# A change to a kernel

A Trainium2 kernel in raw Bass. Each change is traced through the code before it is run; then its result is given, and at the end why.

## The inputs

From the reference program:

~~~python
D_MODEL = 2048
BATCH = 1
SEQ = 256
DEPTH = 2
CHUNK = 64
N_MIXERS = 2
N_A = (DEPTH + N_MIXERS - 1) // N_MIXERS
N_B = DEPTH // N_MIXERS
NORM_EPS = 1e-6
SGU_BLOCK = 128
SGU_WIDTH = 2 * D_MODEL
SGU_GROUPS = 16
SGU_GROUP_DIM = SGU_WIDTH // SGU_GROUPS
MLA_HEADS = 16
Q_LORA_RANK = 448
KV_LORA_RANK = 512
QK_NOPE_DIM = 128
QK_ROPE_DIM = 64
V_HEAD_DIM = 128
MLA_WIDTH = MLA_HEADS * V_HEAD_DIM
ROPE_THETA = 10000.0
Q_BLOCK = 128
DEPTH_2 = 1
HG_HEADS = 8
HG_KDIM = 128
HG_VDIM = 128
HG_QF = HG_HEADS * HG_KDIM
HG_WIDTH = HG_HEADS * HG_VDIM
HG_CHUNK = 64
AT_HEADS = 16
AT_KV_HEADS = 2
AT_HEAD_DIM = 64
AT_GROUP = AT_HEADS // AT_KV_HEADS
AT_WIDTH = AT_HEADS * AT_HEAD_DIM
AT_KV_WIDTH = AT_KV_HEADS * AT_HEAD_DIM
WINDOW = 128
BLOCK = 128
D_FF = 4 * D_MODEL
EPS = 1e-6
SPLIT_SIZES = (HG_QF, HG_QF, HG_WIDTH, HG_WIDTH, AT_WIDTH, AT_KV_WIDTH, AT_KV_WIDTH, D_MODEL, D_MODEL)
D_IN = sum(SPLIT_SIZES)
_drawn_inputs = setup_inputs
def setup_inputs(seed=0):
    out = dict(first_inputs(seed))
    for name, value in second_inputs(seed + 1).items():
        if name != "x":
            out[name + "_2"] = value
    return out
def setup_inputs(seed=0):
    import zlib
    import numpy as np
    out = dict(_drawn_inputs(seed))
    spreads = {}
    factors = {'ada_b': 2.765,
     'sgu_norm_g': 5.411,
     'sgu_b_s': 4.506,
     'mla_q_norm_g': 7.779,
     'mla_kv_norm_g': 3.465,
     'q_norm_2': 3.831,
     'k_norm_2': 5.216,
     'sinks_2': 27.317}
    for name, (base, spread) in spreads.items():
        noise = np.random.default_rng([zlib.crc32(name.encode()), seed]).standard_normal(out[name].shape)
        drawn = base * np.exp(spread * noise) if base else spread * noise
        out[name] = __import__('jax').numpy.asarray(drawn.astype(out[name].dtype))
    for name, factor in factors.items():
        out[name] = (out[name] * factor).astype(out[name].dtype)
    return out
~~~

## The kernel

This version passes the check below. Parts that the changes do not touch are left out, as marked.

~~~python
from collections import namedtuple
from contextlib import ExitStack, contextmanager
import concourse.bass as bass
import numpy as np
from concourse import mybir
ALU = mybir.AluOpType
ACT = mybir.ActivationFunctionType
F32 = mybir.dt.float32
F32R = mybir.dt.float32r
BF16 = mybir.dt.bfloat16
U32 = mybir.dt.uint32
AX = mybir.AxisListType.X
P = 128
T = 2
S = 256
D = 2048
KT = D // P
W2 = 4096
NB = 512
EPS = 1e-6
RAWS = 4
CHUNKS = 4
# ... lines 23 to 53 left out
    def __init__(self, base=0):
        self.base, self.each, self.turn = base, 0, None
    def at(self, more=0):
# ... lines 57 to 61 left out
        self.raw, self.chunk, self.acc, self.stg, self.tg, self.ada, self.nrm, self.dv, self.ac, self.po, self.head, self.swa, self.hg, self.sq, self.kept, self.bsq, self.sums, self.read, self.parts = self.by.values()
# ... lines 63 to 72 left out
        c.turn, c.base = None, start[k] + n_turns * c.each
ADA_HEAD = 8
PHASES, PHASE_W, PHASE_A, LAST_A = 4, 12, 8, 4
GROUPS, LATE = 8, 4
# ... lines 77 to 84 left out
LAST_BANKS = 0
SPATIAL = (0, 4, 1, 5, 2, 6, 3, 7)
HEADS = 16
# ... lines 88 to 106 left out
PIECES = ((0, 0), (0, 1), (1, 0), (1, 1), (0, 2), (1, 2), (0, 3), (1, 3))
PAIRS = tuple((t, p) for t in range(2) for p in range(4)) + tuple((t, p) for p in range(4, 8) for t in range(2))
TILE_PAIRS = tuple((t, p) for t in range(2) for p in range(8))
# ... lines 110 to 112 left out
def opening_chunks():
# ... lines 114 to 119 left out
    for j, h in order:
# ... lines 121 to 124 left out
        ends = h in ((0, 2, 4, 7) if j < LATE else (1, 3, 5, 7))
# ... lines 126 to 166 left out
def ffn_plan():
# ... lines 168 to 170 left out
    loads, places, freed, pairs = [], {}, raw, 0
# ... lines 172 to 190 left out
FFN_LOADS, FFN_PLACES = ffn_plan()
# ... lines 192 to 200 left out
def build(nc, d, out):
    ctx = ExitStack()
    with ctx:
        def sb(name, shape, dt=F32):
            return ctx.enter_context(nc.sbuf_tensor(name, shape, dt))
        def sem(name):
            return ctx.enter_context(nc.semaphore(name))
        cst = sb("cst", [P, C_END])
        va, vb = sb("va", [P, A_ROWS]), sb("vb", [P, B_ROWS])
        mod = sb("mod", [P, 2, 48])
        cond = sb("cond", [P, KT])
        hscale = sb("hscale", [P, KT])
        gpost = sb("gpost", [P, KT])
        gate_t = sb("gate_t", [KT, P])
        gate_out = nc.dram_tensor("gate_out", (2, KT, P), F32, kind="Internal").ap()
        ones = sb("ones", [P, 1])
        acc_t = sb("acc_t", [P, 16, 32])
        parts = sb("parts", [P, 15 * 16])
        quarters = sb("quarters", [P, P])
# ... lines 220 to 226 stand in the diff
        tick = sb("tick", [P, 1])
        a_hi = ctx.enter_context(nc.sbuf_tensor("a_hi", [P, KT, S], F32R, align_bytes=2 * CW))
        a_lo = ctx.enter_context(nc.sbuf_tensor("a_lo", [P, KT, S], F32R, align_bytes=2 * CW))
        hi = ctx.enter_context(nc.sbuf_tensor("hi", [P, CHUNKS, CW], F32R, align_bytes=2 * CW))
        lo = ctx.enter_context(nc.sbuf_tensor("lo", [P, CHUNKS, CW], F32R, align_bytes=2 * CW))
        x = sb("x", [P, T, D])
        v = sb("v", [P, T, W2])
        with nc.sbuf_tensor("y", [P, T, D], F32) as y:
# ... lines 235 to 237 left out
        raw = sb("raw", [P, RAWS, 2 * CW])
        stage = sb("stage", [P, T, NB])
        tf = sb("tf", [P, 2, NB])
        acc, acc_s, acc_b = sb("acc", [P, NB]), sb("acc_s", [P, NB]), sb("acc_b", [P, NB])
# ... lines 242 to 263 left out
        b_hi = ctx.enter_context(nc.sbuf_tensor("b_hi", [P, KT, S], F32R, align_bytes=2 * CW))
        b_lo = ctx.enter_context(nc.sbuf_tensor("b_lo", [P, KT, S], F32R, align_bytes=2 * CW))
        h_q, h_f, kdup = h_qf[:, 0, :, :], h_qf[:, 1, :, :], h_qf
        oml, lb = tf[:, :, :].rearrange("p a b -> p (a b)"), stage[:, :, :].rearrange("p a b -> p (a b)")
        h_d = acc[:, :].rearrange("p (a b) -> p a b", a=2)
        grow = v[:, 0, 0:D]
        block_junk = tf[:, :, :].rearrange("p a b -> p (a b)").bitcast(BF16)
        vflat = v[:, :, :].rearrange("p t n -> p (t n)")
# ... lines 272 to 277 stand in the diff
        m_kn = y[:, 1, 4 * S:8 * S]
        m_s, m_pt = y[:, 1, 0:384], y[:, 1, 384:768]
        m_max, m_sum, m_rec = y[:, 1, 768:770], y[:, 1, 770:772], y[:, 1, 772:774]
        m_t2, m_kr_odd = tf[:, 0, 0:S], tf[:, 1, 0:S]
        sums = cst[:, C_ROPE:C_SLOPE].rearrange("p (k s) -> p k s", k=4)
        first_kept, shared = acc_b[:, :], tf[:, 1, :]
# ... lines 284 to 286 left out
        ps = ctx.enter_context(nc.psum_tensor("ps", [P, 8, NB], F32))
        landed = [sem(f"raw_landed{k}") for k in range(RAWS)]
        hi_ready, lo_ready, chunk_used = (sem(k) for k in ("hi_ready", "lo_ready", "chunk_used"))
        acc_free, stage_free = sem("acc_free"), sem("stage_free")
        small_landed, x_landed, gain_landed, rows_landed = (sem(k) for k in ("small_landed", "x_landed", "gain_landed", "rows_landed"))
        first_landed, constants_landed = sem("first_landed"), sem("constants_landed")
        set_up = sem("set_up")
        vec_turned, vec_kept, cond_ready = sem("vec_turned"), sem("vec_kept"), sem("cond_ready")
        ada_read, ada_acc, ada_summed, ada_kept = sem("ada_read"), sem("ada_acc"), sem("ada_summed"), sem("ada_kept")
        acc_turned, ada_parted, quarters_ready = sem("acc_turned"), sem("ada_parted"), sem("quarters_ready")
        t_turned, t_kept, t_hi, t_lo = (sem(k) for k in ("t_turned", "t_kept", "t_hi", "t_lo"))
        n_ss, n_var, n_sd, n_rstd, n_out = (sem(k) for k in ("n_ss", "n_var", "n_sd", "n_rstd", "n_out"))
        v_ready, ln_done, sp_turned, sp_kept, sp_mixed, vm_act, vm_vec = (sem(k) for k in ("v_ready", "ln_done", "sp_turned", "sp_kept", "sp_mixed", "vm_act", "vm_vec"))
        gain_cols, gate_turned, x_updated = sem("gain_cols"), sem("gate_turned"), sem("x_updated")
        dv_step, po_step = sem("dv_step"), sem("po_step")
        c_ready, kr_kept = sem("c_ready"), sem("kr_kept")
        m_qn_kept, m_kn_kept, m_v_kept, m_roped, m_scored, m_maxed, m_exped, m_turned, m_ptk, m_pv, m_rcp, m_out = (
            sem(k) for k in ("m_qn_kept", "m_kn_kept", "m_v_kept", "m_roped", "m_scored", "m_maxed", "m_exped", "m_turned", "m_ptk", "m_pv", "m_rcp", "m_out"))
        y_ready = sem("y_ready")
        q_cur, w_scored, w_maxed, w_exped, w_scaled, w_turned, w_ptk, w_pv, w_out = (
            sem(k) for k in ("q_cur", "w_scored", "w_maxed", "w_exped", "w_scaled", "w_turned", "w_ptk", "w_pv", "w_out"))
        h_in, h_fg, h_log, h_turned, h_cumk, h_diff, h_exp, h_prod, h_amm, h_am, h_ktk, h_upd, h_st, h_om, h_sq, h_v1, h_sd1, h_done = (
            sem(f"h_{k}") for k in ("in", "fg", "log", "turned", "cumk", "diff", "exp", "prod", "amm", "am", "ktk", "upd", "st", "om", "sq", "v1", "sd1", "done"))
        q_ss, q_sd, q_normed, q_turned, q_kept = (sem(k) for k in ("q_ss", "q_sd", "q_normed", "q_turned", "q_kept"))
# ... lines 311 to 316 stand in the diff
        lb_diff, lb_exp, h_gn, h_kf = (sem(k) for k in ("lb_diff", "lb_exp", "h_gn", "h_kf"))
        wt_zero, h_a_zero = sem("wt_zero"), sem("h_a_zero")
        lb_ready = sem("lb_ready")
        w_mixed, x_mixed, x_mixed_hi, x_mixed_lo, p1_kept, up_relu = (
            sem(k) for k in ("w_mixed", "x_mixed", "x_mixed_hi", "x_mixed_lo", "p1_kept", "up_relu"))
        block = ctx.enter_context(nc.Block())
# ... lines 323 to 347 left out
        def _(sp):
# ... lines 349 to 453 left out
            for slot, free, kind, c, b, s in FFN_LOADS:
                slab_read(sp, free - RAWS - 1)
                if kind == "last":
                    to, source = whole(), kslab(w_down, 4 * c + int(s[1]), b * NB)
                else:
                    w, k0, col = (w_up, 0, c * D + b * 2 * NB) if kind == "up" else (w_out2 if kind == "out" else w_down, 4 * c, b * 2 * NB)
                    if s in "ab":
                        to, source = whole(2, 2 * NB), kslab(w, 2 * k0 + "ab".index(s), col, 2 * NB, 2)
                    else:
                        to, source = whole(), kslab(w, k0 + 1 + int(s[1]), col + (s[0] == "q") * NB)
# ... lines 464 to 499 left out
        def act_steps(act, n, k, last=False):
            for s in range(k):
                if not last or s < k - AHEAD:
                    hi_next(act, n)
                n.chunk.base += 1
        def act_result(act, n, dst, func=ACT.Copy, aset=None, width=NB, normed=False):
# ... lines 506 to 508 left out
            for t in range(T):
# ... lines 510 to 512 left out
                to = stage[:, t, :] if dst is None else dst(t)
# ... lines 514 to 540 left out
        def act_block_squares(act, n, src, b, waits=True):
            if waits:
                act.wait_ge(stage_free, 2 + n.stg.base)
            for t in range(T):
                act.wait_ge(block_sq, n.bsq.at(1))
                nc.scalar.activation(block_junk[:, t * NB:(t + 1) * NB], src[:, t, b * NB:(b + 1) * NB], ACT.Square,
                                     accum_out=bss[:, t, b:b + 1]).then_inc(block_sq, 1)
                n.bsq.base += 1
        def act_pairs_squared(act, n, dst, src, raws=8):
            with turns(act, n, 2, raw=raws, chunk=16, acc=4, stg=0 if dst else 4, bsq=4) as i:
                for b in range(2):
# ... lines 552 to 554 left out
                    for t in range(T):
                        if dst is None:
                            act.wait_ge(stage_free, n.stg.at(t + 1))
                        else:
                            act.wait_ge(acc_free, n.acc.at(3 + t))
                        act.wait_ge(block_sq, n.bsq.at(1))
                        nc.scalar.activation(block_junk[:, t * NB:(t + 1) * NB], src[:, t, cols], ACT.Square,
                                             accum_out=bss[:, t, bass.ds(i * 2 + b, 1)]).then_inc(block_sq, 1)
                        n.bsq.base += 1
        def act_block_squared(act, n, b):
            cols = slice(b * NB, (b + 1) * NB)
            act_result(act, n, lambda t: y[:, t, cols])
            for t in range(T):
                act.wait_ge(acc_free, n.acc.at(3 + t))
                act.wait_ge(block_sq, n.bsq.at(1))
                nc.scalar.activation(gated_junk[:, t * NB:(t + 1) * NB], y[:, t, cols], ACT.Square,
                                     accum_out=bss[:, t, b:b + 1]).then_inc(block_sq, 1)
                n.bsq.base += 1
        def act_squares(act, n, src, ready=None):
            for t in range(T):
                if ready is not None:
                    act.wait_ge(x_updated, ready + t + 1)
                one = src(t)
                if n.sq.base or t:
                    act.wait_ge(n_ss, n.sq.base + t)
                nc.scalar.activation(junk[:, 0:one.shape[-1]], one, ACT.Square, accum_out=ss[:, t:t + 1]).then_inc(n_ss, 1)
            n.sq.base += 2
        def act_root(act, n):
            act.wait_ge(n_var, n.nrm.base + 1)
            if n.nrm.base:
                act.wait_ge(n_rstd, n.nrm.base)
            nc.scalar.activation(sd[:, :], var[:, :], ACT.Sqrt).then_inc(n_sd, 1)
            n.nrm.base += 1
        def act_split(act, n, groups, dst, w=P, scale=None, modulated=False, fresh=False, bank=4):
            for g in range(groups):
# ... lines 590 to 596 left out
                if g == 0 and not fresh:
                    act.wait_ge(chunk_used, n.chunk.base + CHUNKS)
# ... lines 599 to 605 left out
        def act_tile_root(act, n, t):
            act.wait_ge(n_var, n.nrm.base + 1)
            act.wait_ge(n_rstd, n.nrm.base)
            nc.scalar.activation(sd[:, t:t + 1], var[:, t:t + 1], ACT.Sqrt).then_inc(n_sd, 1)
            n.nrm.base += 1
        def act_tile_square(act, n, t, s):
            act.wait_ge(block_sq, n.bsq.at(1))
# ... lines 613 to 623 stand in the diff
            for e in range(0 if rounds_only else 2):
                k, bank = 2 * p + e, ps[:, 4 + i % 4, e * P:(e + 1) * P]
                if layer is None:
                    ins = nc.scalar.activation(a_hi[:, k, to], bank, ACT.Copy, scale=va[:, A_MIX + k:A_MIX + k + 1])
                else:
                    if i >= 4 and e == 0:
                        act.wait_ge(t_lo, n.tg.base - 3)
                    ins = nc.scalar.activation(turned_x[:, i % 4, e, :], bank, ACT.Identity,
                                               bias=mod[:, layer, k:k + 1], scale=hscale[:, k:k + 1])
            if layer is not None:
                if not rounds_only:
                    ins.then_inc(t_kept, 1)
                n.kept.base += 1
                act.wait_ge(t_kept, n.kept.base)
                ins = nc.scalar.activation(a_hi[:, 2 * p:2 * p + 2, to], turned_x[:, i % 4, :, :], ACT.Copy)
            ins.then_inc(t_hi, 1)
            n.tg.base += 1
        def act_mixed_pair(act, n, up=None, between=None, late=None):
            place = FFN_PLACES[n.chunk.base]
            first = n.chunk.base
            def relu(t, second):
                one = v[:, t, up + second * NB:up + (second + 1) * NB]
                nc.scalar.activation(one, one, ACT.Relu, scale=rstd[:, t:t + 1]).then_inc(up_relu, 1)
            for s in range(PAIR):
# ... lines 648 to 651 left out
                if s == 2:
                    act.wait_ge(chunk_used, CHUNKS + first + 1)
                    act.wait_ge(acc_free, n.acc.at(4))
                    nc.scalar.activation(first_kept, ps[:, MIX_BANKS[place.pair][0], :], ACT.Copy).then_inc(p1_kept, 1)
                if up is not None and s in (13, 14):
                    act.wait_ge(acc_free, n.acc.at(s - 8))
                    act.wait_ge(n_rstd, n.nrm.base)
# ... lines 659 to 664 left out
            def second_block():
                for t in range(T):
                    act.wait_ge(acc_free, done + t)
# ... lines 668 to 673 left out
        def _(act):
# ... lines 675 to 682 left out
            act.wait_ge(n_rstd, n.nrm.base)
# ... lines 684 to 690 left out
            def modulated(g):
                act.wait_ge(scales, g + 1)
# ... lines 693 to 699 left out
            def scaled(k):
# ... lines 701 to 703 left out
                for t in range(T):
                    piece = v[:, t, g * NB:(g + 1) * NB]
                    nc.scalar.activation(piece, piece, ACT.Identity, bias=nmr[:, t:t + 1], scale=rstd[:, t:t + 1]).then_inc(ln_scaled, 1)
# ... lines 707 to 771 left out
            for b, banks in enumerate((0, 2, 0)):
                act_steps(act, n, 6 if b else 8)
                act_result(act, n, None, aset=banks)
                act_steps(act, n, 2)
                for t in range(T):
                    act.wait_ge(stage_free, n.stg.at(t + 1))
                    act.wait_ge(block_sq, n.bsq.at(1))
# ... lines 779 to 812 stand in the diff
                    act_steps(act, n, 1)
            act_steps(act, n, 3)
            act_result(act, n, lambda t: v[:, t, D + 448:D + 960])
            act.wait_ge(acc_free, 4 + n.acc.base)
            act_squares(act, n, lambda t: v[:, t, D + 448:D + 960])
            act_root(act, n)
# ... lines 819 to 821 left out
            act_result(act, n, lambda t: v[:, t, D:D + 448], width=448)
            act_steps(act, n, 1)
            act.wait_ge(acc_free, 4 + n.acc.base)
# ... lines 825 to 827 left out
            def keys_kept():
                act.wait_ge(chunk_used, n.chunk.base + 1 + CHUNKS)
# ... lines 830 to 837 left out
            def exped(h):
                act.wait_ge(m_maxed, h + 1)
                for t in range(T):
                    c0, c1 = (0, P) if t == 0 else (P, 3 * P)
                    nc.scalar.activation(m_s[:, c0:c1], m_s[:, c0:c1], ACT.Exp, bias=m_max[:, t:t + 1],
                                         accum_out=m_sum[:, t:t + 1]).then_inc(m_exped, 1)
# ... lines 844 to 851 left out
            act.wait_ge(chunk_used, n.chunk.base + CHUNKS)
            values_kept(0)
            act_steps(act, n, 1)
            act.wait_ge(chunk_used, n.chunk.base + CHUNKS)
            query_kept()
            act_steps(act, n, 1)
            for h in range(HEADS):
                last, ends, turns_y = h == HEADS - 1, h % 4 == 3 and h < HEADS - 1, h % 4 == 1 and h > 4
# ... lines 860 to 892 left out
            act_steps(act, n, 3)
            act_block_squared(act, n, 0)
            for b in range(1, 3):
                act_steps(act, n, 4)
                if b == 1:
                    act.wait_ge(lb_diff, 1)
# ... lines 899 to 930 stand in the diff
            act_steps(act, n, 1)
            pairs(14, 15)
            act_steps(act, n, 1)
            def head_roots(k):
                h0, h1 = QK_HEADS[k]
                act.wait_ge(q_ss, k + 1)
# ... lines 937 to 944 left out
            def mixed_turn(half, i, first=False, last=False):
                act_steps(act, n, 2)
                act.wait_ge(w_maxed, n.swa.at(1))
                for e in range(2):
                    for t in range(T):
                        c0, c1 = (0, P) if t == 0 else (P, 3 * P)
                        nc.scalar.activation(swa_s[:, e, c0:c1], swa_s[:, e, c0:c1], ACT.Exp, bias=w_nm[:, e, t:t + 1],
                                             accum_out=w_sum[:, e, t:t + 1])
# ... lines 953 to 960 left out
                act.wait_ge(chunk_used, n.chunk.at(CHUNKS))
# ... lines 962 to 967 left out
                nc.scalar.activation(h_v[:, :, :], part(2), ACT.Copy).then_inc(acc_free, 2)
# ... lines 969 to 984 left out
                for t in range(T):
                    nc.scalar.activation(h_junk[:, t, :], ps[:, 5, t * P:(t + 1) * P], ACT.Square,
                                         accum_out=h_n[:, 0, t:t + 1]).then_inc(h_sq, 1)
# ... lines 988 to 1098 left out
        def then(dve, n, ins):
            ins.then_inc(dv_step, 1)
            n.dv.base += 1
            dve.wait_ge(dv_step, n.dv.at())
        def ada_sum(dve, n, a, out=acc, chains=(ps[:, 6, :], acc_b[:, :]), between=None):
# ... lines 1104 to 1108 left out
            for j in range(4):
# ... lines 1110 to 1112 left out
                to = chains[j % 2]
# ... lines 1114 to 1127 left out
        def ada_keep(dve, n, layer, col, bank=7, at=0):
# ... lines 1129 to 1147 left out
        def dve_steps(dve, n, k, last=False, ada=False):
            for s in range(k):
                if not last or s < k - AHEAD:
                    lo_next(dve, n)
                if ada and n.chunk.base % 4 == 0:
                    ada_sum(dve, n, n.chunk.base // 4 % 4)
                n.chunk.base += 1
# ... lines 1155 to 1214 left out
        def norm_x(dve, n):
            dve_norm(dve, n, D)
            for t in range(T):
                nc.vector.tensor_scalar(y[:, t, :], x[:, t, :], rstd[:, t:t + 1], None, ALU.mult).then_inc(n_out, 1)
# ... lines 1219 to 1228 left out
        def layer_in(dve, n, layer):
            then(dve, n, nc.vector.scalar_tensor_tensor(
                out=hscale[:, :], in0=mod[:, layer, 16:32], scalar=1.0, in1=va[:, A_PRE + 16 * layer:A_PRE + 16 * layer + 16],
                op0=ALU.add, op1=ALU.mult))
            dve_split_modulated(dve, n, 8, a_hi, a_lo, scale=lambda k: hscale[:, k:k + 1], shift=lambda k: mod[:, layer, k:k + 1])
        def layer_out(dve, n, layer):
            blocks_norm(dve, n)
            for t in range(T):
                dve.wait_ge(y_gated, 8 * layer + 5 + t)
                nc.vector.scalar_tensor_tensor(out=x[:, t, :], in0=y[:, t, :], scalar=rstd[:, t:t + 1], in1=x[:, t, :],
                                               op0=ALU.mult, op1=ALU.add).then_inc(x_updated, 1)
# ... lines 1240 to 1259 stand in the diff
            dve.wait_ge(t_turned, n.tg.base + ahead + 1)
            dve.wait_ge(t_kept, n.kept.base + i)
            for e in range(2):
                k = 2 * p + e
                ins = nc.vector.tensor_scalar(turned_x[:, i % 4, e, :], ps[:, 4 + i % 4, e * P:(e + 1) * P],
                                              hscale[:, k:k + 1], mod[:, layer, k:k + 1], ALU.mult, ALU.add)
            ins.then_inc(t_kept, 1)
        def dve_pair(dve, n, i, t, p, layer):
            dve.wait_ge(t_hi, n.tg.base + 1)
            to = slice(t * P, (t + 1) * P)
            if layer is None:
                for e in range(2):
                    k = 2 * p + e
                    ins = nc.vector.scalar_tensor_tensor(out=a_lo[:, k, to], in0=ps[:, 4 + i % 4, e * P:(e + 1) * P],
                                                         scalar=va[:, A_MIX + k:A_MIX + k + 1], in1=a_hi[:, k, to].bitcast(F32),
                                                         op0=ALU.mult, op1=ALU.subtract)
            else:
                ks = slice(2 * p, 2 * p + 2)
                ins = nc.vector.tensor_tensor(a_lo[:, ks, to], turned_x[:, i % 4, :, :], a_hi[:, ks, to].bitcast(F32), ALU.subtract)
            ins.then_inc(t_lo, 1)
            n.tg.base += 1
        def dve_mixed_pair(dve, n, up=None, between=None):
            pair, used = FFN_PLACES[n.chunk.base].pair, CHUNKS + n.chunk.base + 1
            b11, b21, b5, b6, b12 = (ps[:, k, :] for k in MIX_BANKS[pair])
            b22 = ps[:, MIX_BANKS[pair][4] + 1, :]
            def taken(t, second, bank, other, op):
                if up is None:
                    dve.wait_ge(stage_free, n.stg.at(2 * second + t + 1))
                to = stage[:, t, :] if up is None else v[:, t, up + second * NB:up + (second + 1) * NB]
                nc.vector.tensor_tensor(to, bank, other, op).then_inc(acc_free, 1)
            for s in range(PAIR):
                lo_next(dve, n)
                n.chunk.base += 1
                if s == 5:
                    dve.wait_ge(chunk_used, used + 4)
                    dve.wait_ge(p1_kept, pair + 1)
                    then(dve, n, nc.vector.tensor_tensor(shared, b6, first_kept, ALU.subtract))
                    then(dve, n, nc.vector.tensor_tensor(shared_12, b5, shared, ALU.add))
                if s == 7:
                    dve.wait_ge(chunk_used, used + 6)
                    then(dve, n, nc.vector.tensor_tensor(shared, shared, b21, ALU.subtract))
                    then(dve, n, nc.vector.tensor_tensor(shared_22, b5, shared, ALU.add))
                if s == 12:
                    dve.wait_ge(chunk_used, used + 11)
# ... lines 1304 to 1308 left out
            dve.wait_ge(chunk_used, used + PAIR - 1)
# ... lines 1310 to 1323 left out
        def keep_gate(dve, layer):
            dve.wait_ge(gate_turned, layer + 1)
            nc.vector.tensor_copy(gate_t[:, :], ps[0:KT, 6 + layer, 0:P]).then_inc(gate_kept, 1)
# ... lines 1327 to 1330 left out
        def _(dve):
# ... lines 1332 to 1376 left out
            def end_of_block(j):
# ... lines 1378 to 1387 left out
                if j == 10:
# ... lines 1389 to 1391 left out
                    dve.wait_ge(n_rstd, n.nrm.base)
                    nc.vector.scalar_tensor_tensor(out=nmr[:, :], in0=agg[:, :].rearrange("p (t k) -> p t k", k=2)[:, :, 0], scalar=-1.0,
                                                   in1=rstd[:, :], op0=ALU.mult, op1=ALU.mult).then_inc(centred, 1)
# ... lines 1395 to 1455 left out
            then(dve, n, nc.vector.tensor_tensor(mod[:, 0, 32:48], mod[:, 0, 32:48], vb[:, B_ADA + 32:B_ADA + 48], ALU.add))
            gate_cols(dve, n, 0)
            dve_blocks_turning(dve, n, a_hi, a_lo, ada=8)
            keep_gate(dve, 0)
            dve.wait_ge(gate_kept, 1)
            for b in range(3):
                dve_steps(dve, n, 8, ada=True)
# ... lines 1463 to 1474 stand in the diff
            nc.vector.scalar_tensor_tensor(out=hscale[:, :], in0=mod[:, 1, 16:32], scalar=1.0, in1=va[:, A_PRE + 16:A_PRE + 32],
                                           op0=ALU.add, op1=ALU.mult).then_inc(scales, 1)
            n.bsq.base += 7
# ... lines 1478 to 1527 stand in the diff
            ckv = [v[:, t, D + 448:D + 960] for t in range(T)]
            dve_steps(dve, n, 4)
            n.acc.base += 2
            dve_norm(dve, n, 512)
            for t in range(T):
                nc.vector.tensor_scalar(ckv[t], ckv[t], rstd[:, t:t + 1], None, ALU.mult).then_inc(c_ready, 1)
# ... lines 1534 to 1539 left out
            for t in range(T):
                nc.vector.tensor_scalar(cq[t], cq[t], rstd[:, t:t + 1], None, ALU.mult).then_inc(c_ready, 1)
            dve_steps(dve, n, 1)
            def rotate(bank, c0, to, signal):
# ... lines 1544 to 1547 left out
                nc.vector.tensor_tensor(to, m_t, m_t2, ALU.add).then_inc(signal, 1)
# ... lines 1549 to 1560 left out
            def turned(h):
                dve.wait_ge(m_exped, 2 * (h + 1))
                nc.vector.reciprocal(m_rec, m_sum).then_inc(m_rcp, 1)
# ... lines 1564 to 1569 left out
            dve.wait_ge(chunk_used, n.chunk.base + CHUNKS)
# ... lines 1571 to 1583 left out
            for h in range(HEADS):
                last, ends, turns_y = h == HEADS - 1, h % 4 == 3 and h < HEADS - 1, h % 4 == 1 and h > 4
# ... lines 1586 to 1638 left out
            then(dve, n, nc.vector.tensor_scalar(rows[:, 128:192], rows[:, 128:192], 0.125, None, ALU.mult))
# ... lines 1640 to 1642 left out
            for k in range(4):
                piece = slice(k * S, (k + 1) * S)
                then(dve, n, nc.vector.reciprocal(lb[:, piece], oml[:, piece]))
                dve_steps(dve, n, 1)
            then(dve, n, nc.vector.tensor_tensor(oml, oml, lb, ALU.mult))
            dve_steps(dve, n, 1)
# ... lines 1649 to 1698 stand in the diff
            pairs(14, 15)
            dve_steps(dve, n, 2)
            def head_squares(k, evicted=None):
                h0, h1 = QK_HEADS[k]
                dve.wait_ge(acc_free, n.acc.base + 4 if evicted is None else evicted)
                sq = v[:, :, W2 - NB:W2 - NB + 64 * (h1 - h0)]
                then(dve, n, nc.vector.tensor_tensor(sq, y[:, :, 64 * h0:64 * h1], y[:, :, 64 * h0:64 * h1], ALU.mult))
                for t in range(T):
                    ins = nc.vector.tensor_reduce(nrm[:, 0, t, h0:h1], sq[:, t, :].rearrange("p (h c) -> p h c", c=64), AX, ALU.add)
                then(dve, n, ins)
                nc.vector.tensor_scalar(nrm[:, 0, :, h0:h1], nrm[:, 0, :, h0:h1], 1.0 / 64, EPS, ALU.mult, ALU.add).then_inc(q_ss, 1)
# ... lines 1710 to 1884 left out
            banks = LAST_BANKS
# ... lines 1886 to 1907 left out
        def _(pool):
# ... lines 1909 to 2026 left out
            for c in range(5):
                if c < 4:
                    for b in range(4):
                        for t in range(T):
                            pool.wait_ge(up_relu, 8 * c + 2 * b + t + 1)
                            one = v[:, t, c % 2 * D + b * NB:c % 2 * D + (b + 1) * NB]
# ... lines 2033 to 2084 left out
        def pe_mixed_pair(pe, n, x2, x_set, k, between=None):
            pair = FFN_PLACES[n.chunk.base].pair
# ... lines 2087 to 2127 left out
        def pe_ada(pe, n, acc=acc, bank=7, at=0, summed=None):
# ... lines 2129 to 2153 left out
        def pe_group(pe, n, src, g, sem, count, bank=4):
# ... lines 2155 to 2189 left out
        def pe_by_tiles(pe, n, x2, s, places, kts=2, width=NB, begins=False, ends=False, tells=False, before=None):
            for t in range(T):
                for c, k0 in enumerate(places):
                    if before and (t, c) in before:
                        before[t, c]()
                    ins = pe_tile_chunk(pe, n, x2, s, k0, kts, width, t, c, begins and c == 0, ends and c == 3)
                    if t:
                        ins.then_inc(chunk_used, 1)
                    if tells and c == 3 and t == 0:
                        ins.then_inc(half_done, 1)
            n.chunk.base += 4
# ... lines 2201 to 2217 left out
        def _(pe):
            n = Counts()
            mm = nc.tensor.matmul
            A, B = (a_hi, a_lo), (b_hi, b_lo)
# ... lines 2222 to 2234 left out
            def unread(bank, k):
                for _ in range(k):
                    mm(ps[:, bank, 0:P], ident, ident, start=True, stop=True)
# ... lines 2238 to 2247 left out
            for q, (m, j, h, begins, ends) in enumerate(OPENING):
                if begins:
                    pe.wait_ge(acc_free, 2 * m + 2)
# ... lines 2251 to 2293 left out
            def columns():
                pe_ada(pe, n, summed=20)
            def block_in(s, extra=None):
                for c in range(8):
                    pe_chunk(pe, n, A, s, 2 * c, 2, NB, c == 0, c == 7)
                    if extra and c in extra:
                        extra[c]()
                n.acc.base += 2
            pe.wait_ge(acc_free, n.acc.at(2))
            block_in(0)
            pe.wait_ge(gate_kept, 1)
            block_in(2)
            pe.wait_ge(acc_free, n.acc.at())
# ... lines 2307 to 2325 stand in the diff
                (1, 2): lambda: (pair(8), split(6)), (1, 3): lambda: (pair(9), split(7))})
            for c in range(4, 8):
                for i in range(2 * c + 2, min(2 * c + 4, 16)):
                    pair(i)
                split(2 * c + 1)
                pe_chunk(pe, n, A, 0, 2 * c, 2, NB, False, c == 7)
# ... lines 2332 to 2336 left out
            pe_block(pe, n, A, width=448, extra={5: lambda: latent(2, cols(v, D + 448))})
            for c in range(2):
# ... lines 2339 to 2344 left out
                ins.then_inc(chunk_used, 1)
                n.chunk.base += 1
            def keys(g):
# ... lines 2348 to 2356 left out
                ins.then_inc(chunk_used, 2)
# ... lines 2358 to 2362 left out
            def query(h):
# ... lines 2364 to 2372 left out
                ins.then_inc(chunk_used, 1)
                n.chunk.base += 1
            def gates(i):
                if i % 8 == 0:
                    pe.wait_ge(acc_free, n.acc.at(4))
# ... lines 2378 to 2408 left out
            for h in range(HEADS - 1):
                ends, turns_y = h % 4 == 3, h % 4 == 1 and h > 4
# ... lines 2411 to 2442 left out
            banks = n.acc.base // 2 % 2
# ... lines 2444 to 2448 left out
            pairs = lambda *which: [pe_pair(pe, n, i, *TILE_PAIRS[i], 10 + i // 2 + 1, t_lo, turned0) for i in which]
# ... lines 2450 to 2593 left out
            banks = n.acc.base // 2 % 2
# ... lines 2595 to 2616 left out
~~~

## The check

Each version is built for the chip and then run in the instruction-level simulator with its race detector on. The run must end, and the outputs must be finite and agree with the reference within bounds. A version can fail by a data race, a semaphore race, a deadlock, NaN or inf, wrong values, a read of memory that it has not written, or a refusal by the build. The simulator fills memory that was never written with NaN and refuses most reads of bytes that still belong to an earlier tile.

## Change 1, to the kernel above

~~~diff
--- before.py
+++ after.py
@@ -220,7 +220,9 @@
         rows = sb("rows", [P, 272])
         ss, var, sd, rstd = (sb(k, [P, T]) for k in ("ss", "var", "sd", "rstd"))
         bss = sb("bss", [P, T, 4])
-        xss = sb("xss", [P, T, 4])
+        gx = sb("gx", [P, T, 2, 4])
+        gsum = sb("gsum", [P, T, 2])
+        xsq, rgate, cross = (sb(k, [P, T]) for k in ("xsq", "rgate", "cross"))
         early = sb("early", [P, 1])
         cnt = sb("cnt", [P, T, 8, 6])
         agg, nmr = sb("agg", [P, 2 * T]), sb("nmr", [P, T])
@@ -272,6 +274,8 @@
         tile_junk = acc_b[:, :].bitcast(BF16)
         gated_junk = acc_s[:, :].bitcast(BF16)
         turned_x = tf[:, :, :].rearrange("p a (b e s) -> p (a b) e s", b=2, e=2)
+        gated_parts = v[:, 0, D:2 * D].bitcast(BF16).rearrange("p (k n) -> p k n", k=8)
+        crossed_parts = v[:, 1, :].rearrange("p (k n) -> p k n", k=8)
         junk = stage[:, :, :].rearrange("p t n -> p (t n)").bitcast(BF16)
         m_qn, m_t, m_kr, m_qr = (y[:, 0, k * S:(k + 1) * S] for k in range(4))
         m_v = y[:, 0, 4 * S:8 * S].rearrange("p (t c) -> p t c", t=T)
@@ -311,6 +315,7 @@
         stored, ws_landed, ln_scaled = sem("stored"), sem("ws_landed"), sem("ln_scaled")
         vu_done = sem("vu_done")
         block_sq, gate_kept, y_gated = sem("block_sq"), sem("gate_kept"), sem("y_gated")
+        gated_sq, x_crossed = sem("gated_sq"), sem("x_crossed")
         gate_written, gate_landed = sem("gate_written"), sem("gate_landed")
         half_done, x_done = sem("half_done"), sem("x_done")
         xt_kept, rounded, scales, centred = sem("xt_kept"), sem("rounded"), sem("scales"), sem("centred")
@@ -613,11 +618,15 @@
             act.wait_ge(n_ss, n.sq.base)
             nc.scalar.activation(tile_junk[:, 0:NB], ps[:, 2 * s + t, :], ACT.Square, accum_out=bss[:, t, 3:4]).then_inc(block_sq, 1)
             n.bsq.base += 1
-        def act_x_square(act, n, t, b, updated):
-            act.wait_ge(x_updated, updated)
-            act.wait_ge(n_ss, n.sq.base - b % 2)
-            nc.scalar.activation(tile_junk[:, b % 2 * NB:(b % 2 + 1) * NB], x[:, t, b * NB:(b + 1) * NB], ACT.Square, accum_out=xss[:, t, b:b + 1]).then_inc(n_ss, 1)
-            n.sq.base += 1
+        def act_gated_square(act, t, b):
+            nc.scalar.activation(gated_parts[:, 2 * b + t, :], y[:, t, b * NB:(b + 1) * NB], ACT.Square,
+                                 accum_out=gx[:, t, 0, b:b + 1]).then_inc(gated_sq, 1)
+        def act_block_gated(act, layer, b):
+            act.wait_ge(y_gated, 6 * layer + 2 * b + 2)
+            if layer:
+                act.wait_ge(gated_sq, 8)
+            for t in range(T):
+                act_gated_square(act, t, b)
         def act_pair(act, n, i, t, p, layer, rounds_only=False):
             act.wait_ge(t_turned, n.tg.base + 1)
             to = slice(t * P, (t + 1) * P)
@@ -779,34 +788,34 @@
                     nc.scalar.activation(block_junk[:, t * NB:(t + 1) * NB], y[:, t, b * NB:(b + 1) * NB], ACT.Square,
                                          accum_out=bss[:, t, b:b + 1]).then_inc(block_sq, 1)
                     n.bsq.base += 1
+                if b:
+                    act_block_gated(act, 0, b - 1)
             act_steps(act, n, 2)
             nc.scalar.activation(early[:, :], ones[:, :], ACT.Sqrt)
             act_steps(act, n, 1)
+            act_block_gated(act, 0, 2)
             act.wait_ge(stage_free, n.stg.at(2))
             act.wait_ge(half_done, 1)
             act_tile_square(act, n, 0, 1)
             act_tile_root(act, n, 0)
-            act_steps(act, n, 1)
-            for b in range(4):
-                act_x_square(act, n, 0, b, b + 1)
-            act.wait_ge(chunk_used, n.chunk.base + 2 + CHUNKS)
-            act_tile_square(act, n, 1, 1)
-            n.acc.base += 2
+            act.wait_ge(acc_free, n.acc.base + 4)
+            act_gated_square(act, 0, 3)
             act_tile_root(act, n, 0)
             act_steps(act, n, 1)
-            act_tile_root(act, n, 1)
             act.wait_ge(scales, GROUPS + 1)
             act_pair(act, n, 0, *PAIRS[0], 1)
+            act.wait_ge(chunk_used, n.chunk.base + 1 + CHUNKS)
+            act_tile_square(act, n, 1, 1)
+            act_tile_root(act, n, 1)
             act_pair(act, n, 1, *PAIRS[1], 1)
-            act_x_square(act, n, 1, 0, 5)
+            act.wait_ge(acc_free, n.acc.base + 6)
+            act_gated_square(act, 1, 3)
+            n.acc.base += 2
             act_steps(act, n, 1)
-            act_x_square(act, n, 1, 1, 6)
             act_pair(act, n, 2, *PAIRS[2], 1, rounds_only=True)
+            act_tile_root(act, n, 1)
             act_pair(act, n, 3, *PAIRS[3], 1, rounds_only=True)
-            act_x_square(act, n, 1, 2, 7)
-            act_x_square(act, n, 1, 3, 8)
-            act_steps(act, n, 1)
-            act_tile_root(act, n, 1)
+            act_steps(act, n, 2)
             for i in range(4, 16):
                 act_pair(act, n, i, *PAIRS[i], 1)
                 if i in (7, 9, 11, 13):
@@ -899,32 +908,32 @@
                     nc.scalar.activation(oml, oml, ACT.Exp).then_inc(lb_exp, 1)
                 act_steps(act, n, 4)
                 act_block_squared(act, n, b)
+                act_block_gated(act, 1, b - 1)
             nc.scalar.activation(early[:, :], ones[:, :], ACT.Sqrt)
             act_steps(act, n, 5)
+            act_block_gated(act, 1, 2)
             banks = n.acc.base // 2 % 2
             act.wait_ge(half_done, 2)
             act_tile_square(act, n, 0, banks)
             act_tile_root(act, n, 0)
-            act_steps(act, n, 1)
-            for b in range(4):
-                act_x_square(act, n, 0, b, 8 + b + 1)
-            act.wait_ge(chunk_used, n.chunk.base + 2 + CHUNKS)
-            act_tile_square(act, n, 1, banks)
-            n.acc.base += 2
+            act.wait_ge(acc_free, n.acc.base + 5)
+            act_gated_square(act, 0, 3)
             act_tile_root(act, n, 0)
             act_steps(act, n, 1)
+            pairs = lambda *which: [act_pair(act, n, i, *TILE_PAIRS[i], None) for i in which]
+            pairs(0)
+            act.wait_ge(chunk_used, n.chunk.base + 1 + CHUNKS)
+            act_tile_square(act, n, 1, banks)
             act_tile_root(act, n, 1)
-            pairs = lambda *which: [act_pair(act, n, i, *TILE_PAIRS[i], None) for i in which]
-            pairs(0, 1)
+            pairs(1)
+            act.wait_ge(acc_free, n.acc.base + 6)
+            act_gated_square(act, 1, 3)
+            n.acc.base += 2
             act_steps(act, n, 1)
-            act_x_square(act, n, 1, 0, 8 + 5)
-            act_x_square(act, n, 1, 1, 8 + 6)
             pairs(2, 3)
-            act_x_square(act, n, 1, 2, 8 + 7)
-            act_x_square(act, n, 1, 3, 8 + 8)
-            act_steps(act, n, 1)
             act_tile_root(act, n, 1)
             pairs(4, 5)
+            act_steps(act, n, 2)
             pairs(6, 7, 8, 9, 10, 11)
             act_steps(act, n, 1)
             pairs(12, 13)
@@ -1240,20 +1249,39 @@
         def dve_tile_ss(dve, n, t, squares):
             then(dve, n, nc.vector.tensor_reduce(ss[:, t:t + 1], squares[:, t:t + 1, :], AX, ALU.add))
             nc.vector.tensor_scalar(var[:, t:t + 1], ss[:, t:t + 1], 1.0 / D, EPS, ALU.mult, ALU.add).then_inc(n_var, 1)
-        def dve_tile_rstd(dve, n, t):
+        def dve_tile_rstd(dve, n, t, to=rstd):
             dve.wait_ge(n_sd, n.nrm.base + 1)
-            nc.vector.reciprocal(rstd[:, t:t + 1], sd[:, t:t + 1]).then_inc(n_rstd, 1)
+            nc.vector.reciprocal(to[:, t:t + 1], sd[:, t:t + 1]).then_inc(n_rstd, 1)
             n.nrm.base += 1
             dve.wait_ge(n_rstd, n.nrm.base)
+        def dve_crossed(dve, t, b):
+            at = slice(b * NB, (b + 1) * NB)
+            nc.vector.scalar_tensor_tensor(out=crossed_parts[:, 2 * b + t, :], in0=x[:, t, at], scalar=2.0, in1=y[:, t, at],
+                                           op0=ALU.mult, op1=ALU.mult, accum_out=gx[:, t, 1, b:b + 1]).then_inc(x_crossed, 1)
+        def dve_block_crossed(dve, layer, b):
+            dve.wait_ge(y_gated, 6 * layer + 2 * b + 2)
+            for t in range(T):
+                dve_crossed(dve, t, b)
+        def dve_tile_next(dve, n, layer, t):
+            one = slice(t, t + 1)
+            dve.wait_ge(x_crossed, 8 * layer + 7 + t)
+            dve.wait_ge(gated_sq, 8 * layer + 7 + t)
+            then(dve, n, nc.vector.tensor_reduce(gsum[:, t, :], gx[:, t, :, :], AX, ALU.add))
+            then(dve, n, nc.vector.scalar_tensor_tensor(out=cross[:, one], in0=gsum[:, t, 0:1], scalar=rgate[:, one], in1=gsum[:, t, 1:2],
+                                                        op0=ALU.mult, op1=ALU.add))
+            then(dve, n, nc.vector.scalar_tensor_tensor(out=xsq[:, one], in0=cross[:, one], scalar=rgate[:, one], in1=xsq[:, one],
+                                                        op0=ALU.mult, op1=ALU.add))
+            nc.vector.tensor_scalar(var[:, one], xsq[:, one], D * EPS, 1.0 / D, ALU.max, ALU.mult).then_inc(n_var, 1)
         def dve_tile_gated(dve, layer, t, s, frees):
             last = slice(D - NB, D)
             dve.wait_ge(gate_landed, 16 * (layer + 1))
             nc.vector.tensor_tensor(y[:, t, last], ps[:, 2 * s + t, :], grow[:, last], ALU.mult).then_inc(acc_free, frees)
         def dve_x_update(dve, t, b):
             at = slice(b * NB, (b + 1) * NB)
-            nc.vector.scalar_tensor_tensor(out=x[:, t, at], in0=y[:, t, at], scalar=rstd[:, t:t + 1], in1=x[:, t, at],
+            nc.vector.scalar_tensor_tensor(out=x[:, t, at], in0=y[:, t, at], scalar=rgate[:, t:t + 1], in1=x[:, t, at],
                                            op0=ALU.mult, op1=ALU.add).then_inc(x_updated, 1)
-        def dve_x_normal(dve, t, b):
+        def dve_x_normal(dve, t, b, updated):
+            dve.wait_ge(x_updated, updated)
             at = slice(b * NB, (b + 1) * NB)
             nc.vector.tensor_scalar(y[:, t, at], x[:, t, at], rstd[:, t:t + 1], None, ALU.mult).then_inc(n_out, 1)
         def dve_modulated(dve, n, i, t, p, layer, ahead):
@@ -1463,12 +1491,17 @@
                 n.acc.base += 2
                 if b == 1:
                     ada_part(dve, n, 10)
+                if b:
+                    dve_block_crossed(dve, 0, b - 1)
+                else:
+                    then(dve, n, nc.vector.tensor_scalar(xsq[:, :], ss[:, :], D * EPS, None, ALU.add))
             ada_cols(dve, n, 1, 0, 7, 7, 0)
             for k in range(5):
                 lo_next(dve, n)
                 if k in (0, 2):
                     ada_sum(dve, n, 2 + k // 2)
                 n.chunk.base += 1
+            dve_block_crossed(dve, 0, 2)
             ada_keep(dve, n, 1, 28)
             dve.wait_ge(ada_kept, 1 + n.ada.base)
             then(dve, n, nc.vector.tensor_tensor(mod[:, 1, 0:32], mod[:, 1, 0:32], vb[:, B_ADA + 48:B_ADA + 80], ALU.add))
@@ -1478,50 +1511,47 @@
             dve.wait_ge(block_sq, 2 + n.bsq.base)
             dve_tile_ss(dve, n, 0, bss)
             dve_tile_gated(dve, 0, 0, 1, 2)
+            dve_tile_rstd(dve, n, 0, rgate)
+            dve.wait_ge(acc_free, n.acc.base + 4)
+            dve_crossed(dve, 0, 3)
+            dve_tile_next(dve, n, 0, 0)
+            dve_x_update(dve, 0, 0)
+            dve_x_update(dve, 0, 1)
             dve_tile_rstd(dve, n, 0)
-            dve.wait_ge(y_gated, 6)
-            for b in range(4):
-                if b == 3:
-                    dve.wait_ge(acc_free, n.acc.base + 4)
-                dve_x_update(dve, 0, b)
+            dve_x_normal(dve, 0, 0, 1)
+            dve_x_normal(dve, 0, 1, 2)
             dve_steps(dve, n, 1)
-            n.sq.base += 4
-            dve.wait_ge(n_ss, n.sq.base)
-            dve_tile_ss(dve, n, 0, xss)
+            dve_pair(dve, n, 0, *PAIRS[0], 1)
             n.bsq.base += 1
             dve.wait_ge(block_sq, 2 + n.bsq.base)
-            dve_tile_rstd(dve, n, 0)
-            for b in range(2):
-                dve_x_normal(dve, 0, b)
             dve_tile_ss(dve, n, 1, bss)
             dve_tile_gated(dve, 0, 1, 1, 2)
-            dve_tile_rstd(dve, n, 1)
-            dve_x_update(dve, 1, 0)
-            dve_pair(dve, n, 0, *PAIRS[0], 1)
-            dve_x_update(dve, 1, 1)
+            dve_tile_rstd(dve, n, 1, rgate)
+            dve.wait_ge(acc_free, n.acc.base + 6)
+            dve_crossed(dve, 1, 3)
             dve_modulated(dve, n, 2, *PAIRS[2], 1, 1)
             dve_pair(dve, n, 1, *PAIRS[1], 1)
+            dve_tile_next(dve, n, 0, 1)
             dve_modulated(dve, n, 3, *PAIRS[3], 1, 1)
-            dve_steps(dve, n, 1)
-            dve_x_update(dve, 1, 2)
-            dve.wait_ge(acc_free, n.acc.base + 6)
-            dve_x_update(dve, 1, 3)
+            dve_x_update(dve, 1, 0)
+            dve_tile_rstd(dve, n, 1)
             dve_pair(dve, n, 2, *PAIRS[2], 1)
-            dve_steps(dve, n, 1)
+            dve_x_update(dve, 1, 1)
+            dve_x_normal(dve, 1, 0, 3)
             dve_pair(dve, n, 3, *PAIRS[3], 1)
+            dve_x_normal(dve, 1, 1, 4)
             n.kept.base += 16
             n.acc.base += 2
             dve_steps(dve, n, 1)
-            n.sq.base += 4
-            dve.wait_ge(n_ss, n.sq.base)
-            dve_tile_ss(dve, n, 1, xss)
-            dve_tile_rstd(dve, n, 1)
-            dve_x_normal(dve, *PIECES[2])
-            dve_x_normal(dve, *PIECES[3])
+            dve_x_update(dve, 0, 2)
+            dve_steps(dve, n, 2)
+            dve_x_update(dve, 1, 2)
+            dve_x_update(dve, 0, 3)
+            dve_x_update(dve, 1, 3)
             for i in range(4, 16):
                 dve_pair(dve, n, i, *PAIRS[i], 1)
                 if i in (4, 5, 6, 7):
-                    dve_x_normal(dve, *PIECES[i])
+                    dve_x_normal(dve, *PIECES[i], i + 1)
                 if i in (9, 11, 13):
                     dve_steps(dve, n, 1)
             cq = [v[:, t, D:D + 448] for t in range(T)]
@@ -1649,50 +1679,56 @@
             then(dve, n, nc.vector.tensor_tensor(lb, oml, oml, ALU.subtract))
             dve_steps(dve, n, 1)
             nc.vector.tensor_scalar(oml, lb, -1.0, 1.0, ALU.mult, ALU.add).then_inc(lb_ready, 1)
-            dve_steps(dve, n, 8)
+            dve_steps(dve, n, 4)
+            dve_block_crossed(dve, 1, 0)
+            dve_block_crossed(dve, 1, 1)
+            dve_steps(dve, n, 4)
+            dve_block_crossed(dve, 1, 2)
             banks = (n.acc.base + 6) // 2 % 2
             n.acc.base += 6
             n.bsq.base += 7
             dve.wait_ge(block_sq, 2 + n.bsq.base)
             dve_tile_ss(dve, n, 0, bss)
             dve_tile_gated(dve, 1, 0, banks, 1)
+            dve_tile_rstd(dve, n, 0, rgate)
+            dve.wait_ge(acc_free, n.acc.base + 5)
+            dve_crossed(dve, 0, 3)
+            dve_tile_next(dve, n, 1, 0)
+            dve_x_update(dve, 0, 0)
+            dve_x_update(dve, 0, 1)
             dve_tile_rstd(dve, n, 0)
-            dve.wait_ge(y_gated, 12)
-            for b in range(4):
-                if b == 3:
-                    dve.wait_ge(acc_free, n.acc.base + 5)
-                dve_x_update(dve, 0, b)
-            dve_steps(dve, n, 1)
-            n.sq.base += 4
-            dve.wait_ge(n_ss, n.sq.base)
-            dve_tile_ss(dve, n, 0, xss)
+            dve_x_normal(dve, 0, 0, 9)
+            dve_x_normal(dve, 0, 1, 10)
+            dve_x_update(dve, 0, 2)
+            dve_x_update(dve, 0, 3)
+            dve_x_normal(dve, 0, 2, 11)
+            pairs = lambda *which: [dve_pair(dve, n, i, *TILE_PAIRS[i], None) for i in which]
+            pairs(0)
+            dve_x_normal(dve, 0, 3, 12)
             n.bsq.base += 1
             dve.wait_ge(block_sq, 2 + n.bsq.base)
-            dve_tile_rstd(dve, n, 0)
-            normal = lambda t, *blocks: [dve_x_normal(dve, t, b) for b in blocks]
-            pairs = lambda *which: [dve_pair(dve, n, i, *TILE_PAIRS[i], None) for i in which]
-            normal(0, 0, 1)
             dve_tile_ss(dve, n, 1, bss)
-            normal(0, 2, 3)
+            dve_steps(dve, n, 1)
+            pairs(1)
             dve_tile_gated(dve, 1, 1, banks, 1)
-            dve_tile_rstd(dve, n, 1)
+            dve_tile_rstd(dve, n, 1, rgate)
+            dve.wait_ge(acc_free, n.acc.base + 6)
+            dve_crossed(dve, 1, 3)
+            pairs(2, 3)
+            dve_tile_next(dve, n, 1, 1)
+            dve_steps(dve, n, 1)
             dve_x_update(dve, 1, 0)
             dve_x_update(dve, 1, 1)
-            pairs(0, 1)
+            dve_tile_rstd(dve, n, 1)
+            n.acc.base += 2
+            pairs(4, 5)
+            dve_x_normal(dve, 1, 0, 13)
+            dve_x_normal(dve, 1, 1, 14)
             dve_x_update(dve, 1, 2)
-            dve.wait_ge(acc_free, n.acc.base + 6)
             dve_x_update(dve, 1, 3)
             dve_steps(dve, n, 1)
-            pairs(2, 3)
-            n.acc.base += 2
-            n.sq.base += 4
-            dve.wait_ge(n_ss, n.sq.base)
-            dve_tile_ss(dve, n, 1, xss)
-            dve_tile_rstd(dve, n, 1)
-            normal(1, 0, 1)
-            dve_steps(dve, n, 1)
-            pairs(4, 5)
-            normal(1, 2, 3)
+            dve_x_normal(dve, 1, 2, 15)
+            dve_x_normal(dve, 1, 3, 16)
             dve_steps(dve, n, 1)
             pairs(6, 7, 8, 9, 10, 11, 12, 13)
             dve_steps(dve, n, 1)
@@ -2307,19 +2343,18 @@
             block_in(0, {3: lambda: pe_ada_parts(pe, n, 4, 7, 7, 0, 11)})
             for c in range(4):
                 pe_chunk(pe, n, A, 1, 2 * c, 2, NB, False, False)
-            pe_by_tiles(pe, n, A, 1, range(8, 16, 2), ends=True, tells=True, before={(1, 0): columns})
-            n.acc.base += 2
             kept0 = n.kept.base
             split0 = n.tg.base
             normal = lambda t, p: 2 + PIECES.index((t, p // 2)) + 1
             pair = lambda i: pe_pair(pe, n, i, *PAIRS[i], normal(*PAIRS[i]), t_kept, kept0)
             split = lambda i: pe.wait_ge(t_lo, split0 + i + 1)
             n.kept.base += 16
+            pe_by_tiles(pe, n, A, 1, range(8, 16, 2), ends=True, tells=True, before={(1, 0): columns, (1, 3): lambda: pair(0)})
+            n.acc.base += 2
             pe.wait_ge(acc_free, n.acc.at())
-            unread(0, 6)
-            for i in range(4):
+            for i in range(1, 4):
                 pair(i)
-            unread(0, 5)
+            unread(0, 3)
             pe_by_tiles(pe, n, A, 0, range(0, 8, 2), begins=True, before={
                 (0, 0): lambda: split(0), (0, 1): lambda: split(1), (0, 2): lambda: split(2), (0, 3): lambda: (split(3), pair(4)),
                 (1, 0): lambda: (pair(5), split(4)), (1, 1): lambda: (pair(6), pair(7), split(5)),
~~~

### Trace

1. The hunks, in order:
 - Tiles: `xss` goes; `gx` [128,2,2,4], `gsum`, `xsq`, `rgate`, `cross` come.
 - Views: `gated_parts` on v[:,0,D:2D], `crossed_parts` on v[:,1,:].
 - Semaphores: `gated_sq`, `x_crossed`.
 - ACT helpers: `act_x_square` (on `n_ss`) is replaced by `act_gated_square` and `act_block_gated`.
 - ACT layer 0 and layer 1: the order around `act_tile_square(…, 1, …)` changes, and the `chunk_used` wait is rewritten.
 - DVE helpers: `dve_crossed`, `dve_tile_next`; `rgate` as a target; `dve_x_normal` gains a wait.
 - DVE layer 0 and layer 1: sequences rewritten; `xsq` is seeded.
 - PE: `pair(0)` moves into the by-tiles pass at (1, 3); fewer `unread` calls.

2. Algebra. `cross = gsum0*rgate + gsum1` and `xsq = cross*rgate + xsq` give r²Σy² + rΣ2xy + Σx², the square sum of x + r·y. The seed is `ss + D*EPS`, and `var` is `max(xsq, D*EPS)/D`. Are the reduction shapes legal? gx[:,t,:,:] is [128,2,4], reduced over X to gsum[:,t,:] of [128,2]. The operands are fp32 SBUF tiles starting at partition 0. The lines that last write `ss` before the seed are partly left out; no printed line between the opening norm and the seed writes it.

3. Are `gx` and y ordered? `gated_sq` counts 6 for blocks 0 to 2, then 7 for (0,3) and 8 for (1,3). `dve_tile_next` waits `8*layer+7+t`, so at t=0 it waits for 7, which covers all four tile-0 squares. `x_crossed` counts the same way. `dve_x_normal` overwrites y only after that, so these readers of y are finished, and its new `x_updated` wait covers the update, which reads y too. In layer 1 ACT waits `gated_sq >= 8` before reusing `gated_parts`, and DVE has already waited `x_crossed >= 8`. This closes.

4. `x_updated` numbering. Layer 0 issues updates (0,0), (0,1), (1,0), (1,1), (0,2), (1,2), (0,3), (1,3), which is `PIECES` order, and `dve_x_normal(dve, *PIECES[i], i + 1)` matches it. Layer 1 runs 9 to 12 for tile 0 and 13 to 16 for tile 1; the literals agree.

5. Norm counts. ACT calls `act_tile_root` for tiles 0, 0, 1, 1. DVE raises `n_var` as tile_ss(0), tile_next(0), tile_ss(1), tile_next(1), with a reciprocal after each. Both sides add 4 per layer, as before. The `n_ss` raises and both `n.sq.base` advances leave together.

6. `acc_free`. In layer 0 `dve_tile_gated` adds 2 per tile, with old waits of base+4 and base+6; the new DVE and ACT waits use those values. In layer 1 it adds 1 per tile, with waits of base+5 and base+6. ACT now adds its `n.acc.base += 2` after its waits. These agree.

7. Step totals. ACT layer 0 was 2+1+1+1+1+1 and is now 2+1+1+1+2: 7 both times. DVE was 5+1+1+1+1 and is now 5+1+1+2: 9 both times. Layer 1 ACT before `pairs(12, 13)`: 5+1+1+1+1 before, 5+1+1+2 now, equal up to `pairs(6…)`.

8. The rewritten `chunk_used` wait. Old layer 0 had `act_steps(act, n, 1)`, then `act.wait_ge(chunk_used, n.chunk.base + 2 + CHUNKS)`, then `act_tile_square(act, n, 1, 1)`. New has `act_steps(act, n, 1)`, then `n.chunk.base + 1 + CHUNKS`, then the same read. Has another step been added before it, so that the absolute value is kept? Set the base at 0 when the four blocks begin. The loop does 8+2, 6+2, 6+2 = 26 steps, with results taken at 8, 16 and 24. Then 2 and 1 give 29. Old: one more gives 30, and 30+2 = 32, all chunks of four blocks of 8. New: one more likewise gives 30, and 30+1 = 31. `act_gated_square`, `act_tile_root` and `act_pair` do not move `n.chunk.base`. The new threshold is one chunk short.

9. Is the offset read correctly? `act_mixed_pair` waits `CHUNKS + first + 1` for its first chunk, and the DVE form ends on `used + PAIR - 1`, so base+k+CHUNKS means k chunks past base are used. The old 32 also cannot exceed the end of the block: the next by-tiles pass raises `chunk_used` only for t=1, whose `before` entries need tile 1 normalised, which depends on this square. So 32 is the last chunk.

10. Does another wait restore the order? In `pe_by_tiles`, t=1 raises `chunk_used` once per c = 0..3, so 31 arrives after (1,2). The remaining chunk (1,3) still accumulates into the tile-1 bank, ps[:, 3, :] for s=1. Before the read ACT waits for `scales`, for `acc_free` base+4 (tile 0 gated by DVE) and for `t_turned` of pair 0. The map has `(1, 3): lambda: pair(0)`, and `before[t, c]()` runs before `pe_tile_chunk` of (1,3); so `t_turned` precedes the last chunk. `act_tile_square` itself waits on `block_sq` and `n_ss`, neither raised by PE. Nothing orders ACT's read after PE's last write.

11. The two accesses: PE writes bank 3 while ACT's `Square` reads `ps[:, 2 * s + t, :]`, bank 3, over the same partitions. The Trainium skill's PSUM page says that two engines in one bank and quadrant collide and that the hardware does not arbitrate. DVE's later `dve_tile_gated` for tile 1 follows only from `block_sq` in this chain, so it inherits the gap.

12. Layer 1, same check. From a block boundary ACT does 5 and then 1 step, giving 6; old 6+2 = 8, new 6+1 = 7. There `pairs(0)` precedes the wait; the PE placement for that layer is left out, but the count itself stops before chunk 8.

13. Deadlock check. `pair(0)` at (1,3) needs `n_out >= 3`, from DVE's x_normal(0,0). DVE's chain to it needs `half_done` (raised at t=0, c=3), `gate_landed` and ACT's two tile-0 roots, none of which needs (1,3). DVE's `dve_modulated` for pair 2 needs `t_kept` of pair 1 and PE's pair 2, issued after the by-tiles pass. No cycle appears in the printed lines.

14. Weighing. The sums, counters and scratch regions hold up. The one-chunk-short wait leaves a PE write and an ACT read of bank 3 unordered on every schedule, ahead of any value comparison. A partial square sum would also give wrong values, but the race detector should report first. The forecast is a data race on PSUM.

Verdict before the run: it fails with a data race (chance of passing: 5 in 100).

### Result

The version failed with a data race.

~~~text
PsumBankConflict: PSUM bank conflict (core 0): Activation READ(ps) and the earlier PE WRITE(ps) both use PSUM bank 3, partitions 0-31, and nothing orders them: the earlier instruction is PE instruction #3263 and engine Activation is only synchronized with PE instructions through #3257.
Prior Instruction I-14782 :  PE Matmult out=[dt.float32@ps_set+1536:[[4096, 128], [1, 512]]] in=[dt.float32r@lo_set+3584:[[4096, 128], [1, 512]], dt.float32r@a_hi_set+3968:[[4096, 128], [1, 128]]] start_tensor_calc=False stop_tensor_calc=True tile_size=(128, 128) tile_position=(0, 0)  update:S[chunk_used]++1
Current Instruction I-2649 : ACT Activation wait:S[n_ss]>=2 out=[dt.bfloat16@acc_b_set:[[1024, 128], [1, 512]], dt.float32@bss_set+7:[[8, 128], [1, 1]]] in=[dt.float32@ps_set+1536:[[4096, 128], [1, 512]], 0, 1, 0] func=ActivationFunctionType.Square  update:S[block_sq]++1
~~~

## Trying a fix

Step 8 found it, and step 12 its layer 1 copy. The message's PE #3263 is chunk (1, 3)'s stopping matmul into bank 3; Activation, synchronized through #3257, reads without waiting for its `chunk_used` increment. Both waits get `+ 2`, the last chunk of their block.

~~~diff
--- before.py
+++ after.py
@@ -805,5 +805,5 @@
             act.wait_ge(scales, GROUPS + 1)
             act_pair(act, n, 0, *PAIRS[0], 1)
-            act.wait_ge(chunk_used, n.chunk.base + 1 + CHUNKS)
+            act.wait_ge(chunk_used, n.chunk.base + 2 + CHUNKS)
             act_tile_square(act, n, 1, 1)
             act_tile_root(act, n, 1)
@@ -923,5 +923,5 @@
             pairs = lambda *which: [act_pair(act, n, i, *TILE_PAIRS[i], None) for i in which]
             pairs(0)
-            act.wait_ge(chunk_used, n.chunk.base + 1 + CHUNKS)
+            act.wait_ge(chunk_used, n.chunk.base + 2 + CHUNKS)
             act_tile_square(act, n, 1, banks)
             act_tile_root(act, n, 1)
~~~

Both waits now cover the eighth chunk, so the tile-1 square and the DVE read behind `block_sq` follow PE's last write. The new risk is deadlock, but `half_done` already required that chunk's splits in tile 0, and `pair(0)` is served before the wait. Layer 1's PE lines are left out, and the first fault may hide a race over the scratch in `v`; a pass is more likely than not. Chance of passing: 77 in 100.

The patched version passed the check.

The run confirms that the patched version, not run on a chip, passes with both waits raised. It cures the race by ordering the square after tile 1's last matmul. The layer 1 hunk had no run alone, and may add nothing if PE issues its pair there after the block. For layer 1, the forecast's `half_done` argument guesses at a left-out PE call.

## Why change 1 failed

Where no other wait orders a read after the accumulation, its wait on `chunk_used` has to reach the count of the chunk whose matmul closes it, counted from where the step base stands at that line. Before the change, `n.chunk.base + 2 + CHUNKS` stood at the same base in each layer and covered that chunk.

A chip can be harmed: the Trainium skill's PSUM page says that two engines in one bank and quadrant at the same time are not arbitrated, that this raises `PSUM_COLLISION`, and that the colliding reader mostly gets wrong data. Even without overlap, the sum could be partial.

The trace in hindsight. The forecast was right. Steps 8 to 10 decided it and hold. Step 12's count of 7 against 8 also holds, but whether layer 1 raced was not shown: the failing run stopped at layer 0, and that layer's PE lines are left out. The patched version's pass supports steps 2 to 7 and 13 on the seed, the counters and deadlock, as far as the simulator goes. Step 2's origin of `ss` rested partly on left-out lines. No separate second fault showed.

To carry over. When a read of a PSUM result is moved, or the offset of its relative semaphore wait is changed, recompute that wait as an absolute count and check that it, or another wait before the read, covers the chunk whose matmul carries the final stop. A turn issued before that chunk on the PE queue does not stand in for it.
